# A change to a kernel

A Trainium2 kernel in raw Bass. Each change is traced through the code before it is run; then its result is given, and at the end why.

## The inputs

From the reference program:

~~~python
D_MODEL = 1024
BATCH = 1
SEQ = 256
DEPTH = 2
GRID_W = 64
CTX_LEN = 256
CONV_W = 256
CONV_K = 31
RET_HEADS = 6
RET_DK = 32
RET_DV = 64
RET_W = RET_HEADS * RET_DV
RET_CHUNK = 128
RET_GN_EPS = 1e-5
MLA_HEADS = 6
MLA_Q_RANK = 192
MLA_KV_RANK = 128
MLA_D_NOPE = 64
MLA_D_ROPE = 32
MLA_D_V = 64
MLA_W = MLA_HEADS * MLA_D_V
MLA_SCALE = (MLA_D_NOPE + MLA_D_ROPE) ** -0.5
Q_BLOCK = 128
MIX_W = CONV_W + RET_W + MLA_W
ROPE_DIM = 32
ROPE_PAIRS = ROPE_DIM // 4
ROPE_BASE = 10000.0
N_EXPERTS = 16
N_GROUPS = 4
EXPERTS_PER_GROUP = N_EXPERTS // N_GROUPS
TOP_K = 2
D_EXPERT = 256
EPS = 1e-6
IN_SIZES = (2 * CONV_W, RET_HEADS * RET_DK, RET_HEADS * RET_DK, RET_W, RET_W, RET_W,
            MLA_Q_RANK, MLA_KV_RANK, MLA_D_ROPE)
IN_COLS = 2 * CONV_W + 2 * RET_HEADS * RET_DK + 3 * RET_W + MLA_Q_RANK + MLA_KV_RANK + MLA_D_ROPE
kernel_name = "hymba_conv_retnet_mla_groupmoe_dit"
_drawn_inputs = setup_inputs
def setup_inputs(seed: int = 0) -> dict:
    key = jax.random.key(seed)
    ks = jax.random.split(key, 24)
    f32 = jnp.float32
    def nrm(k, shape, scale):
        return jax.random.normal(k, shape, f32) * scale
    D = D_MODEL
    return {
        "x": nrm(ks[0], (BATCH, SEQ, D), 1.0),
        "c": nrm(ks[1], (BATCH, D), 1.0),
        "ctx": nrm(ks[2], (BATCH, CTX_LEN, D), 1.0),
        "c_ctx": nrm(ks[3], (D,), 1.0),
        "ada_w": nrm(ks[4], (DEPTH, D, 6 * D), 0.5 * D ** -0.5),
        "ada_b": nrm(ks[5], (DEPTH, 6 * D), 0.02),
        "norm1_w": 1.0 + nrm(ks[6], (DEPTH, D), 0.05),
        "norm2_w": 1.0 + nrm(ks[7], (DEPTH, D), 0.05),
        "w_in": nrm(ks[8], (DEPTH, D, IN_COLS), D ** -0.5),
        "conv_dw": nrm(ks[9], (DEPTH, CONV_K, CONV_W), CONV_K ** -0.5),
        "conv_b": nrm(ks[10], (DEPTH, CONV_W), 0.02),
        "conv_ln_w": 1.0 + nrm(ks[11], (DEPTH, CONV_W), 0.05),
        "conv_ln_b": nrm(ks[12], (DEPTH, CONV_W), 0.02),
        "mla_q_norm_w": 1.0 + nrm(ks[13], (DEPTH, MLA_Q_RANK), 0.05),
        "mla_w_uq": nrm(ks[14], (DEPTH, MLA_Q_RANK, MLA_HEADS * (MLA_D_NOPE + MLA_D_ROPE)), MLA_Q_RANK ** -0.5),
        "mla_kv_norm_w": 1.0 + nrm(ks[15], (DEPTH, MLA_KV_RANK), 0.05),
        "mla_w_ukv": nrm(ks[16], (DEPTH, MLA_KV_RANK, MLA_HEADS * (MLA_D_NOPE + MLA_D_V)), MLA_KV_RANK ** -0.5),
        "w_out": nrm(ks[17], (DEPTH, MIX_W, D), MIX_W ** -0.5),
        "router_w": nrm(ks[18], (D, N_EXPERTS), D ** -0.5),
        "router_bias": nrm(ks[19], (N_EXPERTS,), 0.01),
        "moe_w_gate": nrm(ks[20], (DEPTH, N_EXPERTS, D, D_EXPERT), D ** -0.5),
        "moe_w_up": nrm(ks[21], (DEPTH, N_EXPERTS, D, D_EXPERT), D ** -0.5),
        "moe_w_down": nrm(ks[22], (DEPTH, N_EXPERTS, D_EXPERT, D), D_EXPERT ** -0.5),
        "final_norm_w": 1.0 + nrm(ks[23], (D,), 0.05),
    }
def setup_inputs(seed=0):
    import zlib
    import numpy as np
    out = dict(_drawn_inputs(seed))
    spreads = {}
    factors = {'conv_b': 8.0,
     'conv_ln_w': 2.747,
     'conv_ln_b': 5.76,
     'mla_q_norm_w': 8.0,
     'mla_kv_norm_w': 8.0}
    for name, (base, spread) in spreads.items():
        noise = np.random.default_rng([zlib.crc32(name.encode()), seed]).standard_normal(out[name].shape)
        drawn = base * np.exp(spread * noise) if base else spread * noise
        out[name] = __import__('jax').numpy.asarray(drawn.astype(out[name].dtype))
    for name, factor in factors.items():
        out[name] = (out[name] * factor).astype(out[name].dtype)
    return out
~~~

## The kernel

This version passes the check below. Parts that the changes do not touch are left out, as marked.

~~~python
from contextlib import ExitStack
import concourse.bass as bass
from concourse import mybir
P = 128
D = 1024
DEPTH = 2
SEQ = 256
NT = 4
KD = D // P
CONV_W, CONV_K = 256, 31
HEADS, RET_DK, RET_DV = 6, 32, 64
CHUNK_PAD = SEQ + CONV_K - 1
# ... lines 13 to 15 left out
N_EXPERTS, EPG, D_EXPERT = 16, 4, 256
N_GROUPS = N_EXPERTS // EPG
EPS, GN_EPS = 1e-6, 1e-5
QKW, VW = 2 * HEADS * RET_DK, HEADS * RET_DV
LATW = Q_RANK + KV_RANK + D_ROPE
BIG = 1e30
GROUP_SLOTS = 2 * P
SLOTS = (N_GROUPS + 1) * GROUP_SLOTS
SLOT_W = D + N_EXPERTS
# ... lines 25 to 29 left out
NQ = [4, 2]
CONV_U, QK_U, V_U, LAT_U, GF_U, GB_U = range(6)
UNIT_COLS = [(0, 512), (512, QKW), (896, VW), (2048, LATW), (1280, VW), (1664, VW)]
N_WSLOT = 3
SCALE_Q, SHIFT_Q, GATE_Q = 0, 1, 2
MOD_UNITS = [(SHIFT_Q, 0), (SHIFT_Q, 1), (SCALE_Q, 0), (SCALE_Q, 1), (GATE_Q, 0), (GATE_Q, 1)]
# ... lines 36 to 53 left out
        for slot, unit in [(c, ("out", l, c)) for c in range(2)] + \
# ... lines 55 to 63 left out
def build(nc, dram, out):
# ... lines 65 to 72 left out
    group_passes = [N_GROUPS + (NQ[l] * P > 2 * GROUP_SLOTS - 1) for l in range(DEPTH)]
    def before(l, per):
        return sum(per[:l])
    with ExitStack() as ctx:
# ... lines 77 to 80 left out
        ps = ctx.enter_context(nc.psum_tensor("ps", [P, 8, 512], F32))
        wring = sb("wring", [P, N_WSLOT, 4096])
        x = sb("x", [P, NT, D])
        hT_buf = sb("hT_buf", [P, 4096])
        mod = sb("mod", [P, 3, 2, D])
        work1 = sb("work1", [P, 4096])
# ... lines 87 to 111 left out
        rstd = sb("rstd", [P, NT])
# ... lines 113 to 126 left out
        flags = sb("flags", [1, 8], mybir.dt.int32)
        hT = hT_buf[:, :].rearrange("p (k n) -> p k n", k=KD)
        retT = hT_buf[:, 0:HEADS * SEQ].rearrange("p (h n) -> p h n", h=HEADS)
        oT = hT_buf[:, 0:6 * 512].rearrange("p (k n) -> p k n", k=6)
        norm_w = work1[:, D:2 * D]
        v_ret = tokens[:, 0:NT * VW].rearrange("p (t n) -> p t n", t=NT)
        gate_act = tokens[:, NT * VW:3 * NT * VW].rearrange("p (f t n) -> p f t n", f=2, t=NT)
        h2 = tokens[:, 0:NT * SLOT_W].rearrange("p (t n) -> p t n", t=NT)
        slot_tok = tokens[:, 0:4 * SLOT_W].rearrange("p (b c n) -> p b c n", b=2, c=2)
        y_back = tokens[:, 0:NT * D].rearrange("p (t n) -> p t n", t=NT)
        zero_rows = tokens[:, 0:SLOT_W]
        slot_hT = hT_buf[:, :].rearrange("p (b c k n) -> p b c k n", b=2, c=2, k=KD)
        h_tok = work1[:, 2 * D:4 * D].rearrange("p (b n) -> p b n", b=2)
        conv_sig = h_tok[:, :, 0:512]
        qkT = work1[:, 0:2048].rearrange("p (f n) -> p f n", f=4)
        masked = work1[:, 2048:4096].rearrange("p (f j n) -> p f j n", f=2, j=4)
        qT = work1[0:D_QK, 0:HEADS * 512].rearrange("p (h n) -> p h n", h=HEADS)
        KT = mod[0:D_QK, 0:2, :, :].rearrange("p a b n -> p (a b n)")[:, 0:HEADS * 512].rearrange(
            "p (h n) -> p h n", h=HEADS)
        conv_in = work2[:, 0:2 * 2 * CHUNK_PAD].rearrange("p (c s n) -> p c s n", c=2, s=2)
        conv_sq = work2[:, 0:1024].rearrange("p (c n) -> p c n", c=2)
        conv_std = work2[:, 0:512]
        acc = work2[:, 1144:2168].rearrange("p (c n) -> p c n", c=2)
# ... lines 150 to 152 left out
        y_moe = work2[:, 0:2048].rearrange("p (c n) -> p c n", c=2)
# ... lines 154 to 158 left out
        silu_buf = work1[:, 0:512].rearrange("p (b n) -> p b n", b=2)
        he_buf = work1[:, 512:1024].rearrange("p (b n) -> p b n", b=2)
# ... lines 161 to 164 left out
        def unit_view(n):
            kind = units[n][0]
            cols = UNIT_COLS[units[n][2]][1] if kind == "in" else 512
# ... lines 168 to 192 left out
        s_sumsq = sem("s_sumsq")
        s_rstd = sem("s_rstd")
        s_scaled = sem("s_scaled")
        s_h = sem("s_h")
# ... lines 197 to 199 left out
        s_sig = sem("s_sig")
        s_glu = sem("s_glu")
# ... lines 202 to 215 left out
        s_ccent = sem("s_ccent")
        s_csq = sem("s_csq")
        s_cvar_ps = sem("s_cvar_ps")
        s_cstd = sem("s_cstd")
        s_cnorm = sem("s_cnorm")
        s_convT = sem("s_convT")
        s_ret_ps = sem("s_ret_ps")
        s_mask = [sem("s_mask_f"), sem("s_mask_b")]
        s_ret_pv = [sem("s_ret_pv_f"), sem("s_ret_pv_b")]
# ... lines 225 to 232 left out
        s_ret_out = sem("s_ret_out")
# ... lines 234 to 255 left out
        s_flags = sem("s_flags")
        s_fill = sem("s_fill")
        s_filled = sem("s_filled")
# ... lines 259 to 267 left out
        s_y_out = [sem(f"s_y_out{c}") for c in range(2)]
        s_back = [sem(f"s_back{t}") for t in range(NT)]
# ... lines 270 to 275 left out
        s_y = [sem(f"s_y{c}") for c in range(2)]
# ... lines 277 to 282 left out
        slots = nc.dram_tensor("slots", (SLOTS, SLOT_W), F32, kind="Internal").ap()
        y_slots = nc.dram_tensor("y_slots", (SLOTS, D), F32, kind="Internal").ap()
# ... lines 285 to 288 left out
        def norm_base(l, a):
            return sum(NORM_TILES[:l]) + (0, 4, 4 + NQ[l])[a] if l < DEPTH else sum(NORM_TILES)
# ... lines 291 to 298 left out
        RET_PASSES = [NQ[l] // 2 for l in range(DEPTH)]
        per_ret = [HEADS * r for r in RET_PASSES]
        SMALL_LOADS = 16 * N_SMALL
        def groups_before(l):
            return sum(group_passes[:l])
# ... lines 304 to 308 left out
        def w_wait(eng, n):
            slot, turn = slot_at[n]
# ... lines 311 to 323 left out
        def _(sp):
            def load_unit(n):
                u = units[n]
                l = u[1]
                slot, turn = slot_at[n]
# ... lines 329 to 334 left out
                if u[0] == "ada":
                    a, j = u[2], u[3]
                    q, half = MOD_UNITS[j]
# ... lines 338 to 358 left out
            def load_expert(l, g, e, gu_sem, dn_sem, which):
# ... lines 360 to 377 left out
                else:
                    sp.dma_start(dn[j], weights("moe_w_down").rearrange("(p f) n -> p f n", f=2)).then_inc(dn_sem[j], 16)
            def load_slots(l, g):
                if g >= 2:
                    sp.wait_ge(s_he, 8 * (groups_before(l) + g - 1))
                for c in range(2):
                    r0 = (2 * g + c) * P
                    sp.dma_start(slot_tok[:, g % 2, c, :], slots[r0:r0 + P, :]).then_inc(
                        s_over_slot if g == N_GROUPS else s_slot[g % 2], 16)
            def load_experts(l):
# ... lines 388 to 390 left out
                sp.wait_ge(s_scattered, 16 * before(l + 1, NQ))
# ... lines 392 to 399 left out
                if group_passes[l] > N_GROUPS:
                    over = sp.value_load(flags[0:1, 4:5], min_val=0, max_val=1)
# ... lines 402 to 409 left out
            for l in range(DEPTH):
                if l:
                    sp.wait_ge(s_convT, 2 * l)
                    sp.wait_ge(s_mla_ps, before(l, per_mla))
                for dst, src in (
                    (w_uq[0:96, :, :], dram["mla_w_uq"][l].rearrange("(k p) n -> p k n", p=96)),
                    (w_ukv[:, :], dram["mla_w_ukv"][l]),
                    (conv_vec[:, :, :], dram["conv_cols"][l]),
                    (q_norm[0:96, :], dram["q_norm_cols"][l]),
# ... lines 419 to 424 stand in the diff
                        load_norm_w(0, 0)
                    if units[n] == ("ada", l + 1, 0, 0) or (l == DEPTH - 1 and units[n] == ("out", l, 1)):
                        load_norm_w(l, 1)
                    if units[n] == ("ada", l + 1, 0, 1):
                        load_norm_w(l + 1, 0)
                    if n == 5:
                        for dst, src in (
# ... lines 432 to 437 left out
                            (r_bias[:, :], dram["router_bias"].rearrange("(a n) -> a n", a=1).to_broadcast([P, N_EXPERTS])),
                        ):
                            sp.dma_start(dst, src).then_inc(s_const, 16)
# ... lines 441 to 446 stand in the diff
            for t in range(2):
                sp.wait_ge(s_final, t + 1)
                sp.dma_start(out[0, t * P:(t + 1) * P, :], h_tok[:, (norm_base(DEPTH, 0) + t) % 2, :]).then_inc(s_out, 16)
            sp.wait_ge(s_out, 32)
        def tok(t):
            return slice(t * P, (t + 1) * P)
        def key_tile(s, slot):
            return 2 + slot if slot < 2 else 2 * s + slot - 2
# ... lines 455 to 460 left out
        def _(pe):
            T = nc.tensor
            def modulate(l, a, u):
# ... lines 464 to 468 left out
                for step in range(2):
                    for strip in range(4):
                        k = 2 * strip + step
                        last = T.matmul(ps[32 * strip:32 * strip + 32, (4 if a and u < 4 else 0) + n % 2, :], c_pad[:, k, :], w[:, k, :],
                                        start=(step == 0), stop=(step == 1),
                                        tile_position=(0, 32 * strip))
# ... lines 475 to 484 left out
            def transpose_h(l, a, tiles):
                for t in tiles:
                    i = norm_base(l, a) + t
                    pe.wait_ge(s_h, i + 1)
# ... lines 489 to 495 left out
            def project_conv(l):
# ... lines 497 to 499 left out
                pe.wait_ge(s_hT, 2 * (norm_base(l, 0) + 4))
# ... lines 501 to 523 left out
            def transpose_qk(l):
                for t in range(NT):
# ... lines 526 to 530 left out
                    for f, (c0, w) in enumerate(((0, 128), (128, 64), (192, 128), (320, 64))):
                        if f < 2 and t >= NQ[l]:
                            continue
                        last = T.transpose(ps[0:w, 6 + t % 2, f * P:(f + 1) * P], qk_tok[:, t, c0:c0 + w], ident[:, :])
                    last.then_inc(s_qkT_ps, 1)
            def transpose_latents(l):
                pe.wait_ge(s_qkT, 2 * NT * (l + 1))
                for t in range(NT):
# ... lines 539 to 541 left out
                    for f, (c0, w) in enumerate(((0, 96), (96, 96), (192, 128), (320, 32))):
                        if f < 2 and t >= NQ[l]:
                            continue
                        last = T.transpose(ps[0:w, 6 + t % 2, f * P:(f + 1) * P], lat_tok[:, t, c0:c0 + w], ident[:, :])
# ... lines 546 to 568 stand in the diff
                    for n, js in enumerate(steps):
                        for f, j in enumerate(js):
                            if n == 0:
                                pe.wait_ge(s_mask[f], r + 1)
                            cols = slice(0, SEQ) if n < len(steps) - 1 else tok(1 - f)
                            at = h % 2 * SEQ
                            last = T.matmul(ps[RET_DV * f:RET_DV * (f + 1), 4 + h // 2, at + cols.start:at + cols.stop],
                                            v_ret[:, key_tile(s, j), h * RET_DV:(h + 1) * RET_DV], masked[:, f, j, cols],
                                            start=(n == 0), stop=(n == len(steps) - 1), tile_position=(0, RET_DV * f))
                            if n == len(steps) - 1:
                                last.then_inc(s_ret_pv[f], 1)
                if s == 0:
                    pe.wait_ge(s_ada_rows, l * ada_per_layer + 8)
                    pe.wait_ge(s_mod, mod_at[(l, 1, 0, 0)])
                scores(0)
                if s == 0:
                    pe.wait_ge(s_proj, before(l + 1, per_proj))
# ... lines 586 to 595 stand in the diff
                for i in range(2):
                    for h in range(HEADS):
                        last = T.transpose(ps[:, RET_BANKS[i][h // 4], tok(h % 4)],
                                           retT[:, h, tok(i)], ident[:, :])
                    last.then_inc(s_retT_ps, 1)
            def conv_mean(l):
                for f in range(2):
                    pe.wait_ge(s_mask[f], before(l, per_ret) + HEADS)
                pe.wait_ge(s_taps, 2 * CONV_K * (l + 1))
                for c in range(2):
                    last = T.matmul(ps[:, 0, 0:NQ[l] * P], ones_mean[:, :], acc[:, c, 0:NQ[l] * P],
# ... lines 607 to 614 left out
            def mla_job(l, i):
                job = MLA_JOBS[l][i]
                j = before(l, per_mla) + i
                bank = 2 + j % 2
                if i >= 2:
                    pe.wait_ge(s_mla_sb, j - 1)
                if job[0] == "k":
                    h = job[1]
                    last = T.matmul(ps[0:D_NOPE, bank, :], w_ukv[:, h * P:h * P + D_NOPE], ckvT[:, :],
                                    start=True, stop=True)
                elif job[0] == "v":
                    vs = w_ukv[:, :].rearrange("p (h n) -> p h n", h=HEADS)[:, :, D_NOPE:]
                    last = T.matmul(ps[:, bank, 0:HEADS * D_V], ckvT[:, tok(job[1])], vs, start=True, stop=True)
                else:
                    _, t, half = job
                    for k in range(2):
                        last = T.matmul(ps[:, bank, 0:288], cqT[0:96, k, tok(t)],
                                        w_uq[0:96, k, half * 288:(half + 1) * 288], start=(k == 0), stop=(k == 1))
                last.then_inc(s_mla_ps, 1)
            def transpose_q(l, t):
                i = before(l, NQ) + t
                if t < 2:
                    pe.wait_ge(s_q_rope, 2 * l + t + 1)
                else:
                    pe.wait_ge(s_mla_sb, before(l, per_mla) + 10 + 2 * (t + 1))
                if t == 0:
                    pe.wait_ge(s_gn_y, 4 * before(l + 1, RET_PASSES))
                else:
                    pe.wait_ge(s_qT, 2 * i)
                for h in range(HEADS):
                    last = T.transpose(ps[0:D_QK, 6 + h // 4, h % 4 * P:(h % 4 + 1) * P],
                                       q_stage[:, t % 2, h * D_QK:(h + 1) * D_QK], ident[:, :])
                last.then_inc(s_qT_ps, 1)
            def attention(l):
# ... lines 649 to 657 left out
                def scores(i):
                    t, h = items[i]
                    if i >= 2:
                        pe.wait_ge(s_exp, n0 + i - 1)
                    keys = slice(0, 512) if t < 2 else slice(SEQ, 512)
                    T.matmul(ps[:, (n0 + i) % 2, 0:keys.stop - keys.start], qT[:, h, tok(t)], KT[:, h, keys],
                             start=True, stop=True).then_inc(s_score_ps, 1)
# ... lines 665 to 673 left out
                def values(i):
# ... lines 675 to 677 left out
                    tiles = range(4) if t < 2 else range(2, 4)
# ... lines 679 to 746 left out
            def experts(l):
# ... lines 748 to 772 left out
                def up(g, items, k):
                    e, c = items[k]
                    gg = groups_before(l) + g
# ... lines 776 to 792 left out
                def turn(g, items, k):
                    gg = groups_before(l) + g
# ... lines 795 to 806 left out
                def down(g, items, k):
                    e, c = items[k]
                    gg = groups_before(l) + g
# ... lines 810 to 852 left out
                for g in range(N_GROUPS):
# ... lines 854 to 858 left out
                    second = pe.value_load(flags[0:1, g:g + 1], min_val=0, max_val=1)
# ... lines 860 to 867 left out
                if group_passes[l] > N_GROUPS:
                    over = pe.value_load(flags[0:1, 4:5], min_val=0, max_val=1)
# ... lines 870 to 889 left out
            for l in range(DEPTH):
                if l:
                    for c in range(2):
                        pe.wait_ge(s_y[c], groups_before(l))
# ... lines 894 to 896 left out
                pe.wait_ge(s_glu, 2 * (l + 1))
                pe.wait_ge(s_sig, 2 * (l + 1))
# ... lines 899 to 913 left out
                for i in range(10):
                    mla_job(l, i)
                conv_var(l)
                if RET_PASSES[l] == 2:
# ... lines 918 to 931 stand in the diff
                pe.wait_ge(s_pT, before(l + 1, per_attn))
                for u in range(4):
                    broadcast(l, 1, u)
# ... lines 935 to 944 left out
        def _(act):
# ... lines 946 to 963 left out
            def square_sums(l, a, tiles):
                for t in tiles:
# ... lines 966 to 970 left out
                    if i:
                        act.wait_ge(s_sumsq, i)
                    S.activation(square_junk, x[:, t, :], ACT.Square, accum_out=rstd[:, t:t + 1]).then_inc(s_sumsq, 1)
            def copy_hT(l, a, tiles):
                for t in tiles:
                    i = norm_base(l, a) + t
                    for b in range(2):
# ... lines 978 to 980 left out
                        dst = h2T[:, t % 2, 4 * b:4 * b + 4, :] if a else hT[:, 4 * b:4 * b + 4, tok(t)]
                        S.activation(dst, ps[:, 6 + b, :].rearrange("p (k n) -> p k n", k=4),
                                     ACT.Copy).then_inc(s_hT, 1)
            def project(l, us):
                dst = {QK_U: qk_tok, V_U: v_ret, LAT_U: lat_tok}
                for i, (u, t) in enumerate(PROJ_JOBS[l]):
                    if u not in us:
                        continue
# ... lines 989 to 995 stand in the diff
                    else:
                        S.activation(gate_act[:, u - GF_U, t, :], got, ACT.Silu).then_inc(s_proj, 1)
                    if u == LAT_U:
# ... lines 999 to 1006 left out
            def copy_qkT(l):
                for t in range(NT):
# ... lines 1009 to 1011 left out
                    S.activation(qkT[:, f0::2, tok(t)], got[:, f0::2, :], ACT.Copy).then_inc(s_qkT, 1)
                    S.activation(qkT[0:64, f0 + 1::2, tok(t)], got[0:64, f0 + 1::2, :], ACT.Copy).then_inc(s_qkT, 1)
            def copy_latT(l):
                act.wait_ge(s_small, 16 * N_SMALL * (l + 1))
                for t in range(NT):
                    act.wait_ge(s_latT_ps, NT * l + t + 1)
                    bank = 6 + t % 2
# ... lines 1019 to 1024 left out
                    S.activation(KT[D_NOPE:D_QK, 0, tok(t)], ps[0:D_ROPE, bank, 3 * P:4 * P], ACT.Copy).then_inc(s_latT, 1)
            def groupnorm_in(l, s):
                g = before(l, RET_PASSES) + s
                for i in range(2):
                    act.wait_ge(s_retT_ps, 2 * g + i + 1)
                    if g:
                        act.wait_ge(s_ret_out, 2 * (g - 1) + i + 1)
# ... lines 1032 to 1036 left out
            def copy_retention(l, s):
                for b in range(3):
                    for f in range(2):
                        act.wait_ge(s_ret_pv[f], before(l, per_ret) + HEADS * s + 2 * (b + 1))
                    S.activation(retT[:, 2 * b:2 * b + 2, :], ps[:, 4 + b, :].rearrange("p (h n) -> p h n", h=2),
                                 ACT.Copy).then_inc(s_retT, 1)
            def groupnorm_sq(l, s):
                for i in range(2):
                    g = 2 * (before(l, RET_PASSES) + s) + i
                    act.wait_ge(s_gn_cent, g + 1)
                    if g:
                        act.wait_ge(s_gn_var, g)
                    S.activation(tmp[:, :].rearrange("p (g n) -> p g n", g=12), gn_y[:, i, :, :],
                                 ACT.Square).then_inc(s_gn_sq, 1)
# ... lines 1051 to 1062 left out
            def mla_copy(l, i):
                job = MLA_JOBS[l][i]
                j = before(l, per_mla) + i
                bank = 2 + j % 2
                act.wait_ge(s_mla_ps, j + 1)
                if job[0] == "k":
                    S.activation(KT[0:D_NOPE, job[1], :], ps[0:D_NOPE, bank, :], ACT.Copy).then_inc(s_mla_sb, 1)
                elif job[0] == "v":
                    S.activation(v_mla[:, job[1], :], ps[:, bank, 0:HEADS * D_V], ACT.Copy).then_inc(s_mla_sb, 1)
                else:
                    _, t, half = job
                    if t >= 2:
                        act.wait_ge(s_qT_ps, before(l, NQ) + t - 1)
                    if t == 0:
                        act.wait_ge(s_cnorm, 2 * (l + 1))
                    S.activation(q_stage[:, t % 2, half * 288:(half + 1) * 288], ps[:, bank, 0:288],
                                 ACT.Copy).then_inc(s_mla_sb, 1)
            def copy_qT(l, t):
                act.wait_ge(s_qT_ps, before(l, NQ) + t + 1)
                for b, n in ((0, 4), (1, 2)):
                    S.activation(qT[:, 4 * b:4 * b + n, tok(t)],
                                 ps[0:D_QK, 6 + b, 0:n * P].rearrange("p (h n) -> p h n", h=n),
                                 ACT.Copy, scale=MLA_SCALE).then_inc(s_qT, 1)
# ... lines 1086 to 1102 left out
            def experts(l):
# ... lines 1104 to 1108 left out
                def silu(g, items, k):
                    gg = groups_before(l) + g
# ... lines 1111 to 1117 left out
                def copy_heT(g, items, k):
                    gg = groups_before(l) + g
# ... lines 1120 to 1133 left out
                act.wait_ge(s_flags, l + 1)
                for r in range(4):
                    slot_copy(0, r)
                for g in range(N_GROUPS):
# ... lines 1138 to 1142 left out
                    second = act.value_load(flags[0:1, g:g + 1], min_val=0, max_val=1)
# ... lines 1144 to 1148 left out
                if group_passes[l] > N_GROUPS:
                    over = act.value_load(flags[0:1, 4:5], min_val=0, max_val=1)
# ... lines 1151 to 1164 left out
            for l in range(DEPTH):
                square_sums(l, 0, range(NT))
                copy_hT(l, 0, range(NT))
                for j in range(2):
                    act.wait_ge(s_conv_ps, 4 * l + j + 1)
                    S.activation(conv_sig[:, j, 0:NQ[l] * P], ps[:, 2 + j, 0:NQ[l] * P], ACT.Sigmoid).then_inc(s_sig, 1)
# ... lines 1171 to 1173 left out
                copy_latT(l)
                copy_retention(l, 0)
                groupnorm_in(l, 0)
                conv_sq_act(l)
# ... lines 1178 to 1195 stand in the diff
                    square_sums(l, 1, [t])
                    if t:
                        copy_hT(l, 1, [t - 1])
                copy_hT(l, 1, [NQ[l] - 1])
                act.wait_ge(s_logit_ps, before(l + 1, NQ))
                S.activation(aff[:, 0:NQ[l], :], ps[:, 2, 0:NQ[l] * N_EXPERTS].rearrange("p (t n) -> p t n", n=N_EXPERTS),
# ... lines 1202 to 1205 left out
        def _(dve):
# ... lines 1207 to 1212 left out
            def rows(l, a, u):
# ... lines 1214 to 1216 left out
                V.tensor_tensor(mod_rows(l, a, u), ps[:, (4 if a and u < 4 else 0) + n % 2, :], ada_bias[:, n % 2, :],
                                ALU.add).then_inc(s_ada_rows, 1)
            def bcast(l, a, u):
                q, half = MOD_UNITS[u]
                for s in range(2):
# ... lines 1222 to 1226 left out
                    if q == SCALE_Q:
                        dve.wait_ge(s_normw, 16 * (2 * l + a + 1))
                        V.scalar_tensor_tensor(out=dst, in0=ps[:, 2 + b % 2, :], scalar=1.0,
                                               in1=norm_w[:, half * 512:(half + 1) * 512],
                                               op0=ALU.add, op1=ALU.mult).then_inc(s_mod, 1)
                    else:
                        V.tensor_copy(dst, ps[:, 2 + b % 2, :]).then_inc(s_mod, 1)
            def scale_tiles(l, a, tiles):
                dve.wait_ge(s_mod, mod_at[(l, a, 4, 0)])
                for t in tiles:
                    i = norm_base(l, a) + t
                    dve.wait_ge(s_rstd, i + 1)
                    if i >= 2 and not a:
                        dve.wait_ge(s_hT_ps, 2 * (i - 1))
                    V.scalar_tensor_tensor(out=h2[:, t, 0:D] if a else h_tok[:, i % 2, :], in0=x[:, t, :],
                                           scalar=rstd[:, t:t + 1], in1=mod[:, SCALE_Q, t // 2, :], op0=ALU.mult, op1=ALU.mult).then_inc(s_scaled, 1)
# ... lines 1243 to 1252 left out
            def rotate(view, t, heads, done, value):
# ... lines 1254 to 1264 left out
                V.tensor_tensor(view, straight, tmp[:, 384:384 + n].rearrange("p (h r) -> p h r", h=heads),
                                ALU.add).then_inc(done, 1)
# ... lines 1267 to 1283 left out
            def taps(l):
                n = NQ[l] // 2
                dve.wait_ge(s_glu, 2 * (l + 1))
                dve.wait_ge(s_small, 16 * N_SMALL * (l + 1))
                for k in range(CONV_K):
                    for c in range(2):
# ... lines 1290 to 1292 left out
                        if k == 0:
                            V.tensor_scalar(dst, src, dw[:, c, 0:1], conv_vec[:, c, CONV_K:CONV_K + 1], ALU.mult, ALU.add).then_inc(s_taps, 1)
                        else:
                            dve.wait_ge(s_taps, i - 1)
                            V.scalar_tensor_tensor(out=dst, in0=src, scalar=dw[:, c, k:k + 1], in1=dst,
                                                   op0=ALU.mult, op1=ALU.add).then_inc(s_taps, 1)
            def masks(l, s):
                k = RET_DK ** -0.5
                for h in range(HEADS):
                    r = before(l, per_ret) + s * HEADS + h
                    dve.wait_ge(s_ret_ps, r + 1)
                    far = [gamma(h) ** P, gamma(HEADS - 1 - h) ** P]
                    def own(slot):
                        bank = 2 * (h % 2) + slot // 2 if s == 0 else h % 2
                        return ps[:, bank, slot % 2 * SEQ:(slot % 2 + 1) * SEQ]
                    def decayed(f, slot, cols, t0, scale):
                        n = cols.stop - cols.start
                        return V.scalar_tensor_tensor(out=masked[:, f, slot, cols], in0=own(slot)[:, cols],
                                                      scalar=float(scale * k), in1=decay[:, f, h, t0:t0 + n],
                                                      op0=ALU.mult, op1=ALU.mult)
                    whole = slice(0, SEQ)
                    if r:
                        dve.wait_ge(s_ret_pv[0], r)
                    if s == 0:
                        decayed(0, 0, whole, P, far[0])
                        decayed(0, 1, whole, P, 1.0)
                    decayed(0, 2, whole, 0, 1.0)
                    decayed(0, 3, slice(P, SEQ), 0, 1.0).then_inc(s_mask[0], 1)
                    if r:
                        dve.wait_ge(s_ret_pv[1], r)
                    if s == 0:
                        decayed(1, 0, whole, 0, 1.0)
                        decayed(1, 1, whole, 0, far[1])
                    decayed(1, 3, whole, P, 1.0)
                    decayed(1, 2, slice(0, P), SEQ, 1.0).then_inc(s_mask[1], 1)
            def groupnorm(l, s):
                g0 = 2 * (before(l, RET_PASSES) + s)
                for i in range(2):
                    dve.wait_ge(s_gn_y, 2 * (g0 + i + 1))
                    chain(V.tensor_reduce(gn_mean[:, i, :], gn_y[:, i, :, :], AX_X, ALU.add))
                    chain(V.tensor_scalar(gn_mean[:, i, :], gn_mean[:, i, :], 1.0 / RET_DV, None, ALU.mult))
                    V.tensor_tensor(gn_y[:, i, :, :], gn_y[:, i, :, :],
                                    gn_mean[:, i, :].rearrange("p (g n) -> p g n", n=1).to_broadcast([P, 12, RET_DV]),
                                    ALU.subtract).then_inc(s_gn_cent, 1)
                for i in range(2):
                    dve.wait_ge(s_gn_sq, g0 + i + 1)
                    V.tensor_reduce(gn_rstd[:, i, :], tmp[:, :].rearrange("p (g n) -> p g n", g=12), AX_X,
                                    ALU.add).then_inc(s_gn_var, 1)
                for i in range(2):
                    dve.wait_ge(s_gn_rstd, g0 + i + 1)
                    V.tensor_tensor(gn_y[:, i, :, :], gn_y[:, i, :, :],
                                    gn_rstd[:, i, :].rearrange("p (g n) -> p g n", n=1).to_broadcast([P, 12, RET_DV]),
                                    ALU.mult).then_inc(s_gn_norm, 1)
            def conv_centre(l):
                n = NQ[l] * P
                dve.wait_ge(s_cmean_ps, l + 1)
                for c in range(2):
                    V.tensor_tensor(acc[:, c, 0:n], acc[:, c, 0:n], ps[:, 0, 0:n], ALU.subtract).then_inc(s_ccent, 1)
            def conv_scale(l):
                n = NQ[l] * P
                dve.wait_ge(s_cstd, l + 1)
# ... lines 1354 to 1356 left out
            def rope_q(l, t):
                dve.wait_ge(s_mla_sb, before(l, per_mla) + 10 + 2 * (t + 1))
                rotate(q_stage[:, t, :].rearrange("p (h r) -> p h r", h=HEADS)[:, :, D_NOPE:], t, HEADS,
                       s_q_rope, 2 * l + t + 1)
# ... lines 1361 to 1395 left out
            def residual(l):
                dve.wait_ge(s_oT_ps, 2 * before(l + 1, NQ))
                for t in range(NQ[l]):
                    for c in range(2):
                        i = 2 * t + c
                        j = 2 * before(l, NQ) + i
                        cols = slice(c * 512, (c + 1) * 512)
# ... lines 1403 to 1410 left out
            def route(l):
# ... lines 1412 to 1470 left out
                rank, over = take([n, N_GROUPS]), take([n, N_GROUPS])
                own = [group_slot[:, j:j + 1, :].to_broadcast([P, n, N_GROUPS]) for j in range(2)]
# ... lines 1473 to 1491 left out
            def experts(l):
                over_gate = tmp[:, 0:2 * EPG].rearrange("p (c e) -> p c e", c=2)
                def hidden(g, items, k):
                    e, c = items[k]
                    gg = groups_before(l) + g
# ... lines 1497 to 1506 left out
                def rows_out(g, c):
                    gg = groups_before(l) + g
# ... lines 1509 to 1520 left out
                for g in range(N_GROUPS):
# ... lines 1522 to 1525 left out
                    second = dve.value_load(flags[0:1, g:g + 1], min_val=0, max_val=1)
# ... lines 1527 to 1531 left out
                if group_passes[l] > N_GROUPS:
                    over = dve.value_load(flags[0:1, 4:5], min_val=0, max_val=1)
                    with dve.If(over > 0):
                        dve.wait_ge(s_over_slot, 32)
                        cols = slot_tok[:, 0, :, D:SLOT_W].rearrange("p c (g e) -> p c e g", g=N_GROUPS)
                        V.tensor_reduce(over_gate, cols, AX_X, ALU.add).then_inc(s_over_gate, 1)
# ... lines 1538 to 1541 left out
                    with dve.Else():
                        dve.drain().then_inc(s_he, 8)
                        for c in range(2):
                            dve.drain().then_inc(s_y[c], 1)
            def combine(l):
                for t in range(NQ[l]):
                    dve.wait_ge(s_back[t], 16 * (l + 1))
                    chain(V.tensor_tensor(y_back[:, t, :], y_back[:, t, :], mod[:, GATE_Q, t // 2, :], ALU.mult))
                    V.tensor_tensor(x[:, t, :], x[:, t, :], y_back[:, t, :], ALU.add).then_inc(s_x2, 1)
# ... lines 1551 to 1561 left out
            for l in range(DEPTH):
# ... lines 1563 to 1574 left out
                norm_latents(l)
                taps(l)
                masks(l, 0)
                conv_centre(l)
# ... lines 1579 to 1594 stand in the diff
                for u in range(4):
                    bcast(l, 1, u)
                residual(l)
                route(l)
# ... lines 1599 to 1601 left out
                if l + 1 < DEPTH:
                    dve.wait_ge(s_h, norm_base(l, 1) + NQ[l])
# ... lines 1604 to 1608 left out
            for t in range(2):
                i = norm_base(DEPTH, 0) + t
                dve.wait_ge(s_rstd, i + 1)
                V.scalar_tensor_tensor(out=h_tok[:, i % 2, :], in0=x[:, t, :], scalar=rstd[:, t:t + 1],
                                       in1=norm_w, op0=ALU.mult, op1=ALU.mult).then_inc(s_final, 1)
        @block.gpsimd
        def _(pool):
            G = nc.gpsimd
# ... lines 1617 to 1619 left out
                ins.then_inc(s_pool, 1)
                pool.wait_ge(s_pool, steps[0])
            def inverse_root(v, n, eps):
                w = v.shape[-1]
# ... lines 1624 to 1640 stand in the diff
                def store(g, c):
                    gg = groups_before(l) + g
# ... lines 1643 to 1651 stand in the diff
                    pool.indirect_dma_start(out=y_back[:, t, :], out_offset=None, in_=y_slots,
                                            in_offset=bass.IndirectOffsetOnAxis(ap=slot_of[:, t:t + 1], axis=0)
                                            ).then_inc(s_back[t], 16)
            G.memset(ada_bias[:, :, :], 0.0).then_inc(s_bias_zero, 1)
            G.memset(c_pad[:, :, :], 0.0).then_inc(s_ones, 1)
            G.memset(zero_rows, 0.0).then_inc(s_fill, 1)
            for g in range(N_GROUPS):
                G.memset(group_slot[:, 0, g:g + 1], float(g * GROUP_SLOTS))
                G.memset(group_slot[:, 1, g:g + 1], float((N_GROUPS - 1 - g) * GROUP_SLOTS))
            G.memset(ones_mean[:, :], 1.0 / CONV_W)
            G.memset(eps_col[:, :], EPS)
            chain(G.memset(half_neg[:, :], -0.5))
            for l in range(DEPTH):
# ... lines 1665 to 1668 left out
                for t in range(NT):
# ... lines 1670 to 1674 left out
                    G.tensor_tensor(v, v, half_neg[:, 0:v.shape[-1]], ALU.pow).then_inc(s_lat_rstd, 1)
# ... lines 1676 to 1680 left out
                for s in range(RET_PASSES[l]):
                    g0 = 2 * (before(l, RET_PASSES) + s)
                    for i in range(2):
                        pool.wait_ge(s_gn_var, g0 + i + 1)
                        inverse_root(gn_rstd[:, i, :], RET_DV, GN_EPS).then_inc(s_gn_rstd, 1)
                    for i in range(2):
# ... lines 1687 to 1692 left out
                        G.tensor_tensor(gate_act[:, 0, t, :], gate_act[:, 0, t, :], gate_act[:, 1, t, :],
                                        ALU.add).then_inc(s_ret_out, 1)
# ... lines 1695 to 1697 left out
def _constants():
# ... lines 1699 to 1712 left out
    for i in range(2):
        for g2, pos in enumerate((t[i] // 64, t[i] % 64)):
            ang = pos[:, None] * inv
            for b in range(2):
                cols = slice(16 * g2 + 8 * b, 16 * g2 + 8 * b + 8)
# ... lines 1718 to 1725 left out
def kernel(**inputs):
# ... lines 1727 to 1731 left out
    cols = np.concatenate([np.asarray(inputs["conv_dw"])] +
# ... lines 1733 to 1742 left out
~~~

## The check

Each version is built for the chip and then run in the instruction-level simulator with its race detector on. The run must end, and the outputs must be finite and agree with the reference within bounds. A version can fail by a data race, a semaphore race, a deadlock, NaN or inf, wrong values, a read of memory that it has not written, or a refusal by the build. The simulator fills memory that was never written with NaN and refuses most reads of bytes that still belong to an earlier tile.

## Change 1, to the kernel above

~~~diff
--- before.py
+++ after.py
@@ -419,6 +419,8 @@
                     (kv_norm[:, :], dram["mla_kv_norm_w"][l].rearrange("(p k) -> p k", k=1)),
                 ):
                     sp.dma_start(dst, src).then_inc(s_small, 16)
+                if l:
+                    sp.wait_ge(s_back[NQ[l - 1] - 1], 16 * l)
                 for n in range(layer_ends[l - 1] if l else 0, layer_ends[l]):
                     load_unit(n)
                     if n == 1:
@@ -441,6 +443,8 @@
                         sp.wait_ge(s_fill, 1)
                         for j in range(SLOTS // P):
                             sp.dma_start(slots[j * P:(j + 1) * P, :], zero_rows).then_inc(s_filled, 16)
+                        for j in range(SLOTS // P - 2, SLOTS // P):
+                            sp.dma_start(y_slots[j * P:(j + 1) * P, :], zero_rows[:, 0:D]).then_inc(s_filled, 16)
                 load_experts(l)
             sp.wait_ge(s_mod, len(mods))
             sp.dma_start(norm_w, dram["final_norm_w"].rearrange("(a n) -> a n", a=1).to_broadcast([P, D])).then_inc(s_normw, 16)
@@ -546,23 +550,28 @@
                     last.then_inc(s_latT_ps, 1)
             def retention(l, s):
                 r0 = before(l, per_ret) + s * HEADS
-                def scores(h):
-                    r = r0 + h
-                    if s == 0 and h < 2:
-                        pe.wait_ge((s_glu, s_sig)[h], 2 * (l + 1))
-                    elif s == 1 and h < 2:
-                        pe.wait_ge((s_ccent, s_cstd)[h], (2 * (l + 1), l + 1)[h])
-                    else:
-                        pe.wait_ge(s_mask[0], r - 1)
-                        pe.wait_ge(s_mask[1], r - 1)
-                    q0, side = 32 * (h % 4), h // 4
-                    qs = qkT[q0:q0 + 32, side, s * SEQ:(s + 1) * SEQ]
-                    for slot in (range(4) if s == 0 else (2, 3)):
-                        bank = 2 * (h % 2) + slot // 2 if s == 0 else h % 2
-                        last = T.matmul(ps[:, bank, slot % 2 * SEQ:(slot % 2 + 1) * SEQ],
-                                        qkT[q0:q0 + 32, 2 + side, tok(key_tile(s, slot))], qs, start=True, stop=True,
-                                        tile_position=(q0, 0))
-                    last.then_inc(s_ret_ps, 1)
+                def scores(h0):
+                    pair = (h0, h0 + 1)
+                    for h in pair:
+                        r = r0 + h
+                        if s == 0 and h < 2:
+                            pe.wait_ge((s_glu, s_sig)[h], 2 * (l + 1))
+                        elif s == 1 and h < 2:
+                            pe.wait_ge((s_ccent, s_cstd)[h], (2 * (l + 1), l + 1)[h])
+                        else:
+                            pe.wait_ge(s_mask[0], r - 1)
+                            pe.wait_ge(s_mask[1], r - 1)
+                    slots = range(4) if s == 0 else (2, 3)
+                    for slot in slots:
+                        for h in pair:
+                            q0, side = 32 * (h % 4), h // 4
+                            bank = 2 * (h % 2) + slot // 2 if s == 0 else h % 2
+                            last = T.matmul(ps[:, bank, slot % 2 * SEQ:(slot % 2 + 1) * SEQ],
+                                            qkT[q0:q0 + 32, 2 + side, tok(key_tile(s, slot))],
+                                            qkT[q0:q0 + 32, side, s * SEQ:(s + 1) * SEQ], start=True, stop=True,
+                                            tile_position=(q0, 0))
+                            if slot == slots[-1]:
+                                last.then_inc(s_ret_ps, 1)
                 def sums(h):
                     r = r0 + h
                     steps = [(j, j) for j in range(2) if s == 0] + [(2, 3), (3, 2)]
@@ -586,10 +595,11 @@
                     pe.wait_ge(s_latT, lat_evacs(l, NT))
                 else:
                     pe.wait_ge(s_gn_y, 4 * (before(l, RET_PASSES) + s))
-                for h in range(HEADS):
-                    if h + 1 < HEADS:
-                        scores(h + 1)
+                for h in range(0, HEADS, 2):
+                    if h + 2 < HEADS:
+                        scores(h + 2)
                     sums(h)
+                    sums(h + 1)
             def turn_retention(l, s):
                 g = before(l, RET_PASSES) + s
                 pe.wait_ge(s_retT, 3 * (g + 1))
@@ -918,14 +928,15 @@
                     retention(l, 1)
                     turn_retention(l, 1)
                 pe.wait_ge(s_gn_y, 4 * before(l + 1, RET_PASSES))
+                for i in range(4):
+                    mla_job(l, 10 + i)
                 for u in range(2):
                     modulate(l, 1, u)
                 for t in range(NQ[l]):
-                    mla_job(l, 10 + 2 * t)
-                    mla_job(l, 11 + 2 * t)
-                    if t:
-                        transpose_q(l, t - 1)
-                transpose_q(l, NQ[l] - 1)
+                    transpose_q(l, t)
+                    if t + 2 < NQ[l]:
+                        mla_job(l, 14 + 2 * t)
+                        mla_job(l, 15 + 2 * t)
                 for u in range(2, 4):
                     modulate(l, 1, u)
                 attention(l)
@@ -989,7 +1000,7 @@
                     j = before(l, per_proj) + i
                     act.wait_ge(s_proj_ps, j + 1)
                     if l == 0 and u == V_U and t == 0:
-                        act.wait_ge(s_filled, 16 * (SLOTS // P))
+                        act.wait_ge(s_filled, 16 * (SLOTS // P + 2))
                     got = ps[:, 4 + j % 2, 0:UNIT_COLS[u][1]]
                     if u in dst:
                         S.activation(dst[u][:, t, :], got, ACT.Copy).then_inc(s_proj, 1)
@@ -1178,18 +1189,20 @@
                 for i in range(10):
                     mla_copy(l, i)
                 conv_std_act(l)
-                groupnorm_sq(l, 0)
+                if RET_PASSES[l] == 2:
+                    copy_retention(l, 1)
+                    groupnorm_sq(l, 0)
                 conv_out(l)
                 if RET_PASSES[l] == 2:
-                    copy_retention(l, 1)
                     groupnorm_in(l, 1)
-                    groupnorm_sq(l, 1)
+                for i in range(4):
+                    mla_copy(l, 10 + i)
+                groupnorm_sq(l, RET_PASSES[l] - 1)
                 for t in range(NQ[l]):
-                    mla_copy(l, 10 + 2 * t)
-                    mla_copy(l, 11 + 2 * t)
-                    if t:
-                        copy_qT(l, t - 1)
-                copy_qT(l, NQ[l] - 1)
+                    copy_qT(l, t)
+                    if t + 2 < NQ[l]:
+                        mla_copy(l, 14 + 2 * t)
+                        mla_copy(l, 15 + 2 * t)
                 softmax(l)
                 copy_oT(l)
                 for t in range(NQ[l]):
@@ -1579,16 +1592,16 @@
                 if RET_PASSES[l] == 2:
                     masks(l, 1)
                 conv_scale(l)
-                groupnorm(l, 0)
                 if RET_PASSES[l] == 2:
-                    groupnorm(l, 1)
+                    groupnorm(l, 0)
+                for t in range(2):
+                    rope_q(l, t)
                 for f in range(2):
                     dve.wait_ge(s_ret_pv[f], before(l + 1, per_ret))
-                dve.wait_ge(s_ret_out, 2 * before(l + 1, RET_PASSES))
                 for u in range(2):
                     rows(l, 1, u)
-                for t in range(2):
-                    rope_q(l, t)
+                groupnorm(l, RET_PASSES[l] - 1)
+                dve.wait_ge(s_ret_out, 2 * before(l + 1, RET_PASSES))
                 for u in range(2, 4):
                     rows(l, 1, u)
                 attention(l)
@@ -1624,17 +1637,19 @@
                 chain(G.tensor_scalar(v, v, 1.0 / n, eps, ALU.mult, ALU.add))
                 return G.tensor_tensor(v, v, half_neg[:, 0:w], ALU.pow)
             def norm(l, a, tiles, shift=True):
-                for t in range(tiles):
-                    i = norm_base(l, a) + t
-                    pool.wait_ge(s_sumsq, i + 1)
-                    inverse_root(rstd[:, t:t + 1], D, EPS).then_inc(s_rstd, 1)
-                    if shift:
+                behind = 0 if a else 1
+                for t in range(tiles + behind):
+                    if t < tiles:
+                        pool.wait_ge(s_sumsq, norm_base(l, a) + t + 1)
+                        inverse_root(rstd[:, t:t + 1], D, EPS).then_inc(s_rstd, 1)
+                    if shift and t >= behind:
+                        i = norm_base(l, a) + t - behind
                         pool.wait_ge(s_scaled, i + 1)
                         h = h2[:, t, 0:D] if a else h_tok[:, i % 2, :]
-                        G.tensor_tensor(h, h, mod[:, SHIFT_Q, t // 2, :], ALU.add).then_inc(s_h, 1)
+                        G.tensor_tensor(h, h, mod[:, SHIFT_Q, (t - behind) // 2, :], ALU.add).then_inc(s_h, 1)
             def dispatch(l):
                 pool.wait_ge(s_gates, l + 1)
-                pool.wait_ge(s_filled, 16 * (SLOTS // P))
+                pool.wait_ge(s_filled, 16 * (SLOTS // P + 2))
                 for t in range(NQ[l]):
                     pool.indirect_dma_start(out=slots, out_offset=bass.IndirectOffsetOnAxis(ap=slot_of[:, t:t + 1], axis=0),
                                             in_=h2[:, t, :], in_offset=None).then_inc(s_scattered, 16)
@@ -1643,9 +1658,30 @@
                     pool.wait_ge(s_y[c], gg + 1)
                     r0 = (2 * g + c) * P
                     pool.dma_start(y_slots[r0:r0 + P, :], y_moe[:, c, :]).then_inc(s_y_out[c], 16)
-                for g in range(group_passes[l]):
-                    store(g, 1)
+                def skip(g, c):
+                    gg = groups_before(l) + g
+                    pool.wait_ge(s_y[c], gg + 1)
+                    r0 = (2 * g + c) * P
+                    pool.dma_start(y_slots[r0:r0 + 1, 0:N_EXPERTS], y_moe[0:1, c, 0:N_EXPERTS]).then_inc(s_y_out[c], 16)
+                pool.wait_ge(s_flags, l + 1)
+                for g in range(N_GROUPS):
+                    if l:
+                        second = pool.value_load(flags[0:1, g:g + 1], min_val=0, max_val=1)
+                        with pool.If(second > 0):
+                            store(g, 1)
+                        with pool.Else():
+                            skip(g, 1)
+                    else:
+                        store(g, 1)
                     store(g, 0)
+                if group_passes[l] > N_GROUPS:
+                    over = pool.value_load(flags[0:1, 4:5], min_val=0, max_val=1)
+                    with pool.If(over > 0):
+                        for c in (1, 0):
+                            store(N_GROUPS, c)
+                    with pool.Else():
+                        for c in (1, 0):
+                            skip(N_GROUPS, c)
                 for c in range(2):
                     pool.wait_ge(s_y_out[c], 16 * groups_before(l + 1))
                 for t in range(NQ[l]):
~~~

### Trace

1. Hunks in diff order.
 - SP: new wait `s_back[NQ[l - 1] - 1] >= 16 * l` before layer l's unit loads.
 - SP: two more zero DMAs, into `y_slots` rows for `j` = 8, 9, counted on `s_filled`.
 - PE `retention`: `scores` now takes a pair of heads, banks 0 to 3; it touches `s_ret_ps`, `s_mask`, `qkT`.
 - PE: the head loop steps by 2, with `scores(h + 2)` before `sums(h)` and `sums(h + 1)`.
 - PE tail: four `mla_job`s come before `modulate`, and `transpose_q` is reordered (banks 2, 3, 6, 7).
 - ACT: `s_filled` bound is raised; `copy_retention`, `groupnorm_sq`, `mla_copy` and `copy_qT` are reordered.
 - DVE: `rope_q` moves before `rows`, and the last `groupnorm` moves after them.
 - Pool: `norm` gets a one-tile lag for `a == 0`; `dispatch` has a new bound; `store` becomes conditional, with `skip`.

2. The SP wait. For l = 1 it asks `s_back[3] >= 16`. Layer 0's gather posts this after `s_y_out` is full. SP has issued `load_experts(0)` by then, and at l = 0 the wait is absent. Nothing in layer 0 can stick on this line.

3. The zero fill. `SLOTS` = 5 * 256 = 1280, so `SLOTS // P` = 10, and the new DMAs have j = 8 and 9, rows 1024 to 1279, inside `y_slots`. The source `zero_rows[:, 0:D]` is written by the Pool memset behind `s_fill`. There are 12 DMAs in all and both printed waiters ask 16 * 12 = 192. This is the full total, which the Trainium skill (DMA: Bandwidth & Descriptors) requires before data counts as landed. ACT overwrites `tokens` through `v_ret` only after that count. This closes.

4. Pool `norm` at l = 0, a = 0, tiles = 4, behind = 1. Trip t = 0: wait `s_sumsq >= 1`, rstd 0. Trip 1: `s_sumsq >= 2`, rstd 1, then i = 0, `s_scaled >= 1`, shift tile 0. Trip 2 shifts tile 1, and trip 4 shifts tile 3 only. Could DVE starve? `scale_tiles` for i = 2 waits `s_hT_ps >= 2`, which needs `s_h >= 1`, and Pool delivers that in trip 1 without needing scaled tile 2. For i = 3 it waits `s_hT_ps >= 4`, which needs `s_h >= 2`, delivered in trip 2 from scaled tile 1. There is no cycle. With a = 1 the lag is 0 and the index is as before; the `h2[:, t, ...]` index is only used there.

5. Pair scores, banks. For s = 0, h = 0 uses banks 0 and 1 at row tile 0, and h = 1 uses banks 2 and 3 at row tile 32. Alternating matmuls therefore run from different row tiles but into different banks; the collision the Trainium skill describes in its PSUM page needs the same bank and quadrant. Heads 2 and 3 reuse banks 0 to 3 from row tiles 64 and 96, after mask waits. For s = 1 the banks are 0 and 1, again one per head. No bank conflict appears here.

6. Pair scores, increments. At the last slot both heads increment `s_ret_ps`, h first, then h + 1. Matmuls complete in program order, so `s_ret_ps >= r + 1` still means head r is done.

7. Pair scores, waits. Question: can the second pair's waits be met before any `sums`? Take l = 0, s = 0, r0 = 0. `scores(0)` takes the `h < 2` branch for both heads, waiting on `s_glu` and `s_sig`, and brings `s_ret_ps` to 2. The loop then starts at h = 0; since `0 + 2 < 6`, it calls `scores(2)` first. Its pair is (2, 3):
 - head 2: r = 2, waits `s_mask[0] >= 1` and `s_mask[1] >= 1`;
 - head 3: r = 3, waits `s_mask[0] >= 2` and `s_mask[1] >= 2`.
 Both waits stand before any matmul of the pair, and before `sums(0)` in PE's stream.

8. The DVE side, `masks(0, 0)`. Head 0: r = 0, waits `s_ret_ps >= 1`, and `if r:` skips the pv wait. Four products are written, with `.then_inc(s_mask[0], 1)`, then the backward ones with `s_mask[1]`. Both stand at 1. Head 1: r = 1, `s_ret_ps >= 2` is met. Then comes `dve.wait_ge(s_ret_pv[0], r)`, that is `s_ret_pv[0] >= 1`. This guards `masked`, which holds one head only: `masked[:, f, slot, cols]` has no head index. The sole printed increment of `s_ret_pv[f]` is in `sums`, at `n == len(steps) - 1`, one per head. The first is in `sums(0)`.

9. Joining the two. PE stands at `s_mask[0] >= 2` inside `scores(2)`. The second increment of `s_mask[0]` comes from head 1 in `masks`, which stands behind `s_ret_pv[0] >= 1`. That comes from `sums(0)`, which PE issues only after `scores(2)`. Could another engine raise either count? The names belong to these two functions in the printed code; ACT and the conv code only wait on them. Could PE's reorder window help? It only pulls weight loads ahead, not matmuls past a sequencer wait. The cycle is closed.

10. Comparison with the old order. There, `scores(h + 1)` before `sums(h)` asked at h = 1 for `s_mask >= 1`, met by head 0 without any `sums`. At h = 2, `scores(3)` asked `s_mask >= 2`, with `sums(0)` and `sums(1)` already issued. The old run-ahead was thus one head, matching the single `masked` buffer; the new one requires head h + 1 masked before `sums(h)`. A middle trip, h = 2, would show the same: `scores(4)` asks `s_mask >= 4`, and head 3's masks ask `s_ret_pv >= 3`, from `sums(2)` still to come.

11. Remaining places, briefly. PE's `mla_job` 10 to 13 before `modulate` match ACT's `mla_copy` 10 to 13, and `transpose_q(0)` waits `s_q_rope`, given by the moved `rope_q`. `rope_q` uses `tmp`, and the last `groupnorm_sq` also writes `tmp` on ACT; the ordering of that pair is not traced here. In `skip`, y_moe is copied for one short row to keep `s_y_out` counts at 16 per pass, so both branches balance. All of this lies after layer 0's retention and is not reached.

12. Weighing. The PE and DVE cycle in the first retention pass depends on counts alone, so it is met on every schedule and with any data. Everything earlier that was printed (fill, norm lag, first pair of scores) closes. The possible `tmp` overlap is later. The forecast is a hang: PE waiting `s_mask[0] >= 2`, DVE waiting `s_ret_pv[0] >= 1`, with the other engines piling up behind them.

Verdict before the run: it deadlocks (chance of passing: 2 in 100).

### Result

The version deadlocked.

~~~text
DeadlockException: Deadlock detected!
simulate(): machine quiescent with 25 timeline(s) still parked — deadlock:
  core 0 I-128: parked on SemWait { wait: SyncWait { sync_type: semaphore, id: 118, ant_name: Some("s_ada_rows"), wait_mode: sem_ge_imm, wait_value: Some(9), wait_reg: None }, receive_overhead_ns: 0 }
  core 0 I-5226: parked on SemWait { wait: SyncWait { sync_type: semaphore, id: 153, ant_name: Some("s_ret_pv_f"), wait_mode: sem_ge_imm, wait_value: Some(2), wait_reg: None }, receive_overhead_ns: 4 }
  core 0 I-6754: parked on SemWait { wait: SyncWait { sync_type: semaphore, id: 153, ant_name: Some("s_ret_pv_f"), wait_mode: sem_ge_imm, wait_value: Some(1), wait_reg: None }, receive_overhead_ns: 7 }
  core 0 I-8356: parked on SemWait { wait: SyncWait { sync_type: semaphore, id: 160, ant_name: Some("s_gn_var"), wait_mode: sem_ge_imm, wait_value: Some(1), wait_reg: None }, receive_overhead_ns: 35 }
[cut]
~~~

## Trying a fix

Step 9 found it: I-6754 parks at `s_ret_pv_f` >= 1, while `scores(2)` needs `s_mask[0]` >= 2; the rest of the message is cut. The repair must issue `sums(h)` before `scores(h + 2)`; moving it keeps the pairs without a second `masked` buffer.

~~~diff
--- before.py
+++ after.py
@@ -597,7 +597,7 @@
                     pe.wait_ge(s_gn_y, 4 * (before(l, RET_PASSES) + s))
                 for h in range(0, HEADS, 2):
+                    sums(h)
                     if h + 2 < HEADS:
                         scores(h + 2)
-                    sums(h)
                     sums(h + 1)
             def turn_retention(l, s):
~~~

`sums(0)` needs only head 0's masks and releases `s_ret_pv` >= 1; head 1's masks then bring `s_mask` to 2 for `scores(2)`, and `sums(1)` follows. Later pairs repeat this, and the count totals stay. The remaining risk lies in what the hang hid: `rows` before `s_ret_out`, the moved `rope_q` and its use of `tmp`, and the conditional stores. Their printed waits appear to close, but some lines are left out. Chance of passing: 82 in 100.

The patched version passed the check.

The run confirms that `sums(h)` ahead of `scores(h + 2)` breaks the cycle; the patched version was not run on a chip. It cures the fault and keeps the paired scores, but gives up issuing the next pair before `sums(h)`. "must issue" is too strong: two `masked` buffers, with the DVE waits and indices changed to suit, could also break the cycle. The later hunks passed together; none is proven alone.

## Why change 1 failed

The deciding rule comes from the code: each in-order queue waits for an increment that stands behind the other's wait. In the first kernel `scores(h + 1)` ran one head ahead, and that order let the DVE wait protect the single `masked` buffer without a cycle. A chip would hang too (not run); the Trainium skill, Debugging Trainium Hangs, lists unsatisfiable semaphore waits as a cause.

The trace in hindsight. The forecast was right, and steps 7 to 9 decided it. The parked I-6754 confirms the DVE half; the PE half is cut from the message. The recount holds: 12 fill DMAs give 192, head 3's r - 1 is 2, and the middle trip has `scores(4)` asking 4 while head 3 asks 3. Step 11 left its `tmp` doubt open. The deadlock does not test it; the patched version keeps the change's order of `rope_q` and `groupnorm_sq`, and passed the check.

To carry over. When a producer loop is made to run further ahead of its consumer, compare on each trip the largest count its waits ask for with what the other engine can reach before the next consumer call, given how many items the shared buffer holds.
